# Two-layer token mixer with MLP, gated embeddings and RMS norms

A Trainium2 kernel in raw Bass for eight cores, and a series of changes to it. Each change is traced through the code, then its result is given.

`build` records the work of five engines through `P.op`, which keeps for each buffer the tokens of its last writer and of its readers and turns them into semaphore waits, which `replay` emits with the programs. Tokens are split into four prompt tiles of 512 columns and one sample tile of 128; each layer projects, pools and convolves them, adds residuals, and runs an MLP and a gate. The tensor engine accumulates into eight PSUM banks handed out in rotation by `next_bank`, which skips `reserved` ones, while weight blocks stream into nine ring slots through `first_blocks` and `ws_pump`. A `Norm` sums squares on the tensor engine, applies Ln and Exp with scale -0.5 on ACT in the PSUM bank, and multiplies on DVE in `apply`; the agenda `A` spaces these steps in issue order. In the final norm of tile 3, three of the eight blocks are instead multiplied on Pool from a copy of the scale in `Z_T`.

## The inputs

The reference program's inputs, by name, type and shape, before any split over the cores:

~~~text
x_prompt: float32 [8, 2048, 1024]
x_sample: float32 [128, 8, 1024]
state_pool: float32 [2, 128, 15, 512]
state_conv: float32 [2, 128, 2, 512]
p_prompt: float32 [2, 8, 2048, 256]
p_sample: float32 [2, 128, 8, 256]
norm_mix: float32 [2, 1024]
w_in: float32 [2, 1024, 2048]
pool_w: float32 [2, 4, 128, 128]
pool_scale: float32 [2, 512]
conv_w: float32 [2, 3, 512]
conv_b: float32 [2, 512]
w_out: float32 [2, 1024, 1024]
norm_mlp: float32 [2, 1024]
w_up: float32 [2, 1024, 4096]
w_down: float32 [2, 4096, 1024]
norm_ple: float32 [2, 1024]
w_ple_gate: float32 [2, 1024, 1024]
w_ple_proj: float32 [2, 256, 1024]
norm_f: float32 [1024]
~~~

## The kernel

This version passes the check below. Parts that the changes do not touch are left out, as marked.

~~~python
import numpy as np
from contextlib import ExitStack
import concourse.bass as bass
import concourse.mybir as mybir
from concourse.bass_utils import run_bass_kernel_spmd
F32 = mybir.dt.float32
BF16 = mybir.dt.bfloat16
AF = mybir.ActivationFunctionType
ALU = mybir.AluOpType
NCORES = 8
D = 1024
KT = 8
SEQ = 2048
NS = 128
NSEQ = 16
DSEQ = 8
DEPTH = 2
DFF = 4096
PLE = 256
EPS = 1e-6
POOL_BUF = 15
CONV_BUF = 2
HE = POOL_BUF + 1
ER = POOL_BUF + DSEQ
CR = CONV_BUF + DSEQ
TW = [512, 512, 512, 512, 128]
TOFF = [0, 512, 1024, 1536, 2048]
NTOK = SEQ + NS
NT = 5
SMP = 4
NSLOT = 9
V_NMIX, V_NMLP, V_NPLE, V_NF, V_PSC, V_CW, V_CB = 0, 16, 32, 48, 56, 64, 88
NVEC = 96
class Ch:
    def __init__(self, name):
        self.name = name
        self.count = 0
        self.sem = None
class Buf:
    __slots__ = ("w", "r", "arena")
    def __init__(self, arena=False):
        self.w = {}
        self.r = {}
        self.arena = arena
def _merge(dst, src):
    for c, v in src.items():
        if dst.get(c, 0) < v:
            dst[c] = v
class Prog:
    ENGS = ["pe", "act", "dve", "pool", "sp"]
    def __init__(self):
        self.engs = {n: Ch(n) for n in self.ENGS}
        self.progs = {n: [] for n in self.ENGS}
        self.waited = {n: {} for n in self.ENGS}
        self.chans = []
        self.barrier = {}
        self.arena_bufs = []
    def chan(self, name):
        c = Ch(name)
        self.chans.append(c)
        return c
    def abuf(self):
        b = Buf(arena=True)
        self.arena_bufs.append(b)
        return b
    def stage_barrier(self):
        for b in self.arena_bufs:
            _merge(self.barrier, b.w)
            _merge(self.barrier, b.r)
    def op(self, eng, fn, reads=(), writes=(), signal=True, chan=None):
        need = {}
        for b in reads:
            _merge(need, b.w)
        for b in writes:
            _merge(need, b.w)
            _merge(need, b.r)
            if b.arena:
                _merge(need, self.barrier)
        waits = []
        wd = self.waited[eng]
        pe_ch = self.engs["pe"]
        for c, v in need.items():
            if eng == "pe" and c is pe_ch:
                continue
            if wd.get(c, 0) < v:
                waits.append((c, v))
                wd[c] = v
        if chan is not None:
            chan.count += 16
            tok = {chan: chan.count}
            sig = (chan, 16)
        else:
            ch = self.engs[eng]
            tok = {ch: ch.count + 1}
            if signal:
                ch.count += 1
                sig = (ch, 1)
            else:
                sig = None
        self.progs[eng].append((waits, fn, sig))
        for b in reads:
            _merge(b.r, tok)
        for b in writes:
            b.w = dict(tok)
            b.r = {}
        return tok
class Agenda:
    def __init__(self):
        self.now = 0.0
        self.items = []
        self.n = 0
    def after(self, ahead, fn):
        self.n += 1
        self.items.append((self.now + ahead, self.n, fn))
    def advance(self, by):
        to = self.now + by
        while self.items:
            it = min(self.items, key=lambda z: (z[0], z[1]))
            if it[0] > to:
                break
            self.items.remove(it)
            self.now = it[0]
            it[2]()
        self.now = to
    def drain(self):
        while self.items:
            it = min(self.items, key=lambda z: (z[0], z[1]))
            self.items.remove(it)
            self.now = max(self.now, it[0])
            it[2]()
def build():
    nc = bass.Bass("TRN2", target_bir_lowering=False)
    dt_in = lambda name, shape: nc.dram_tensor(name, shape, F32, kind="ExternalInput").ap()
    dt_out = lambda name, shape: nc.dram_tensor(name, shape, F32, kind="ExternalOutput").ap()
# ... lines 135 to 153 left out
    P = Prog()
    A = Agenda()
    es = ExitStack()
    with es:
        sb = lambda name, shape, dt: es.enter_context(nc.sbuf_tensor(name, shape, dt))
# ... lines 159 to 167 left out
        EH = sb("EH", [128, 4, NSEQ * POOL_BUF], F32)
        CVH = sb("CVH", [128, DEPTH, 4, NSEQ * CONV_BUF], F32)
# ... lines 170 to 178 left out
        psum = [es.enter_context(nc.psum_tensor(f"ps{i}", [128, 512], F32)) for i in range(8)]
        af = lambda off, n: arena[:, off:off + n]
        E_T = [pE[:, i * 528:(i + 1) * 528] for i in range(4)]
        T_T = [af(0, 528), af(528, 528)]
        CV_T = [af(1056, 516), af(1572, 516)]
        Z_T = af(2088, 512)
        R_T = [af(0, 512), af(512, 512), af(1024, 512), af(1536, 512)]
        G_T = [af(0, 512), af(512, 512)]
        TMP_T = [af(1024, 512), af(1536, 512)]
# ... lines 188 to 204 left out
        CVHB = [[Buf() for _ in range(4)] for _ in range(DEPTH)]
# ... lines 206 to 208 left out
        EB = [P.abuf() for _ in range(4)]
        EhB = [P.abuf() for _ in range(4)]
        TB = [P.abuf() for _ in range(2)]
        CVB = [P.abuf() for _ in range(2)]
        CVhB = [P.abuf() for _ in range(2)]
        ZB = P.abuf()
        RB = [P.abuf() for _ in range(4)]
        GB = [P.abuf() for _ in range(2)]
        TMPB = [P.abuf() for _ in range(2)]
# ... lines 218 to 221 left out
        def rot(key, n):
            i = st[key]
            st[key] = (i + 1) % n
            return i
        def next_bank():
            while True:
                b = rot("bank", 8)
                if b not in reserved:
                    return b
# ... lines 231 to 237 left out
        def vcol(c):
            return vec[:, c:c + 1]
        wq = []
        for l in range(DEPTH):
# ... lines 242 to 246 left out
            wq += [w_ple[l]] + [w_gate[l, i] for i in range(4)]
        ws = dict(issued=0, taken=0, free=[True] * NSLOT, slot={}, limit=4)
        w_in_at = {i for i, w in enumerate(wq) if w.shape[0] == 2}
        def first_blocks():
            for cc in range(2):
                for i in range(4):
                    o = slice(cc * KT * 128, (cc + 1) * KT * 128)
                    P.op("pool", lambda e, i=i, cc=cc, o=o: e.dma_start(out=ring[:, i, o], in_=wq[i][cc]),
                         reads=[hB[1][0]] if i + cc == 0 else [], writes=[lateB[i] if cc else slotB[i]], chan=(late_ch if cc else ring_ch)[i])
            for i in range(4):
                ws["slot"][i] = i
                ws["free"][i] = False
                by_col[i] = True
            ws["issued"] = 4
        def ws_pump():
            while ws["issued"] < min(ws["limit"], len(wq)) and any(ws["free"]):
                i = ws["issued"]
                s_ = ws["free"].index(True)
                ws["slot"][i] = s_
                by_col[s_] = i in w_in_at
# ... lines 267 to 270 left out
                P.op("pool", lambda e, dst=dst, src=src: e.dma_start(out=dst, in_=src),
                     writes=[slotB[s_]] + lateB[s_:s_ + 1], chan=ring_ch[s_])
                ws["free"][s_] = False
                ws["issued"] += 1
        def ws_more(limit):
            ws["limit"] = limit
            ws_pump()
        def ws_take():
            i = ws["taken"]
            ws["taken"] += 1
            assert i < ws["issued"], "weight block not yet issued"
            return ws["slot"][i]
        def ws_free(s_):
            ws["free"][s_] = True
            ws_pump()
        def wcol(s_, cc, k):
            o = (cc * KT + k) * 128 if by_col[s_] else k * 256 + cc * 128
            return ring[:, s_, o:o + 128]
        def mm(b, o, w, lhs, lB, rhs, rB, start, stop):
            P.op("pe", lambda e: e.matmul(psum[b][:, o:o + w], lhsT=lhs, rhs=rhs, start=start, stop=stop),
                 reads=lB + rB, writes=[psB[b]], signal=stop)
        held = set()
        xn_is = [None] * NT
        def sB(s_, cc):
            return [slotB[s_]] + (lateB[s_:s_ + 1] if cc else [])
        def proj(s_, cc, act, actB, t, want=None, also=(), part=None):
            assert want is None or xn_is[t] == want, "activations not yet normalized"
            lo, tw = part or (0, TW[t])
            b = next_bank()
            for k in range(KT):
                mm(b, 0, tw, wcol(s_, cc, k), sB(s_, cc) + list(also), act[t][:, k, lo:lo + tw], [actB[k][t]], k == 0, k == KT - 1)
            return b
        def step(t, n=KT, part=None):
            A.advance(n * ((part[1] if part else TW[t]) / 2400.0 + 0.0025))
        def load_x(t, parts=2, after=()):
            src = x_s if t == SMP else x_p[t]
            n = KT // parts
            for i in range(parts):
                ks = slice(i * n, i * n + n)
                P.op("sp", lambda e, src=src, t=t, ks=ks: e.dma_start(out=h[t][:, ks, :], in_=src[:, ks, :]),
                     reads=list(after), writes=[hB[k][t] for k in range(i * n, i * n + n)], chan=x_ch[rot("x", 14)])
        P.op("pool", lambda e: e.memset(ones[:], 1.0), writes=[onesB])
        P.op("act", lambda e: e.activation(out=sqs[:, 0, 0:1], in_=ones[:, 0:1], func=AF.Square), reads=[onesB], writes=[sqsB[0]])
        P.op("sp", lambda e: e.dma_start(out=vec[:], in_=vecs), writes=[vecB], chan=misc_ch[0])
        load_x(0, 4)
        for i in range(16):
            P.op("pool", lambda e, i=i: e.memset(invcnt[:, i:i + 1], 1.0 / (i + 1)), writes=[invB])
        first_blocks()
        load_x(SMP, 1, after=[slotB[3]])
        load_x(1, 4)
        P.op("sp", lambda e: e.dma_start(out=EH[:], in_=sp_in[0]), writes=EHB, chan=eh_ch)
        P.op("sp", lambda e: e.dma_start(out=CVH[:], in_=sc_in), writes=CVHB[0] + CVHB[1], chan=misc_ch[1])
        for t in range(2, 4):
            load_x(t)
        stage = fm_all[:, KT * TOFF[3] + 6 * 512:KT * TOFF[3] + 8 * 512].bitcast(F32)
        P.op("sp", lambda e: e.dma_start(out=stage, in_=pool_w[0].rearrange("p a b -> p (a b)")), writes=[fmB[6][3], fmB[7][3]], chan=pw_ch)
        class Norm:
            def __init__(self, t, gbase, dst, dstB, extra=(), gathered=False, part=None, head=None):
                self.t, self.gbase, self.dst, self.dstB, self.extra = t, gbase, dst, dstB, list(extra)
                self.lo, self.tw = part or (0, TW[t])
                self.head, self.waiting, self.rooted, self.ending = head, [], False, False
                self.b = None
                self.done = 0
                self.gathered = gathered and t != SMP
            def square(self, k, eng="act"):
                t, lo, tw = self.t, self.lo, self.tw
                if t == SMP:
                    q = (sqs[:, k, :], [sqsB[k]], 20 + k)
                else:
                    q = self.buffer()
                assert q[2] not in held, "squares not yet summed"
                held.add(q[2])
                if eng == "act":
                    P.op("act", lambda e: e.activation(out=q[0][:, 0:tw], in_=h[t][:, k, lo:lo + tw], func=AF.Square),
                         reads=[hB[k][t]], writes=q[1])
                else:
                    P.op("dve", lambda e: e.tensor_tensor(out=q[0], in0=h[t][:, k, :], in1=h[t][:, k, :], op=ALU.mult),
                         reads=[hB[k][t]], writes=q[1])
                return q
            def buffer(self):
                if not self.gathered:
                    return sq_bufs[rot("sq", len(sq_bufs))]
                i = sqf_free.pop(0)
                return (sqf[:, i, :], sqfB[i], i)
            def gather(self, k, q):
                if k == 0:
                    self.acc = q
                    return None
                acc = self.acc
                o = acc
                if k == KT - 1:
                    i = rot("sqa", 2)
                    o = (sqa[:, i, :], [sqaB[i]], 30 + i)
                P.op("pool", lambda e: e.tensor_tensor(out=o[0], in0=acc[0], in1=q[0], op=ALU.add),
                     reads=acc[1] + q[1], writes=o[1])
                for z in [q] + ([acc] if k == KT - 1 else []):
                    held.discard(z[2])
                    sqf_free.append(z[2])
                return o
            def stat(self, q):
                tw = self.tw
                if self.b is None:
                    self.b = next_bank()
                    reserved.add(self.b)
                n = 1 if self.gathered else KT
                b, first, last = self.b, self.done == 0, self.done == n - 1
                held.discard(q[2])
                self.done += 1
                P.op("pe", lambda e: e.matmul(psum[b][:, 0:tw], lhsT=ones[:], rhs=q[0][:, 0:tw], start=first, stop=last),
                     reads=q[1] + [onesB], writes=[psB[b]])
                if last and self.head is None:
                    self.finish()
                return last
            def finish(self):
                self.ln()
                for n in self.waiting:
                    n.ln()
                self.exp()
                for n in self.waiting:
                    n.exp()
                self.rooted = True
            def ln(self):
                b, tw = self.b, self.tw
                P.op("act", lambda e: e.activation(out=psum[b][:, 0:tw], in_=psum[b][:, 0:tw], func=AF.Ln, scale=1.0 / D, bias=EPS),
                     reads=[psB[b]], writes=[psB[b]])
            def exp(self):
                b, tw = self.b, self.tw
                if self.ending:
                    P.op("act", lambda e: e.activation(out=Z_T, in_=psum[b][:], func=AF.Exp, scale=-0.5), reads=[psB[b]], writes=[ZB])
                    self.share()
                P.op("act", lambda e: e.activation(out=psum[b][:, 0:tw], in_=psum[b][:, 0:tw], func=AF.Exp, scale=-0.5),
                     reads=[psB[b]], writes=[psB[b]])
            def share(self):
                for k in (4, 5, 6):
                    P.op("pool", lambda e, k=k: e.tensor_tensor(out=self.dst[:, k, :], in0=h[3][:, k, :], in1=Z_T, op=ALU.mult),
                         reads=[hB[k][3], ZB], writes=[self.dstB[k]])
            def apply(self, k):
                if self.ending and k in (4, 5, 6):
                    return
                t, lo, tw, b = self.t, self.lo, self.tw, self.b
                P.op("dve", lambda e: e.scalar_tensor_tensor(out=self.dst[:, k, lo:lo + tw], in0=h[t][:, k, lo:lo + tw], scalar=vcol(self.gbase + k),
                                                             in1=psum[b][:, 0:tw], op0=ALU.mult, op1=ALU.mult),
                     reads=[hB[k][t], psB[b], vecB], writes=[self.dstB[k]] + self.extra)
                if k == KT - 1:
                    A.after(9.0, lambda: reserved.discard(b))
                if k == KT - 1 and self.dst is xn[t]:
                    xn_is[t] = self.gbase
            def squares(self, lo=0, hi=KT):
                if lo == 0:
                    self.qs = []
                self.qs += [self.square(k) for k in range(lo, hi)]
            def sums(self, lo=0, hi=KT):
                for q in self.qs[lo:hi]:
                    self.stat(q)
            def applies(self):
                for k in range(KT):
                    self.apply(k)
            def whole(self, engs=("act", "dve"), fill=(0, 0, 0, 0)):
                for k in range(0, KT, 2):
                    qs = [self.square(k + i, engs[i]) for i in range(2)]
                    for q in qs:
                        self.stat(q)
                    warm(fill[k // 2])
                for k in range(KT):
                    self.apply(k)
            def follow(self, k, wait, lag, pace, then=None, gap=1.5, glag=8.7):
                def apply(i):
                    self.apply(i)
                    if i + 1 == KT and then is not None:
                        then()
                def square():
                    q = self.square(k)
                    if self.ending and k in (4, 5, 6):
                        P.op("act", lambda e: e.activation(out=h[3][:, k, :], in_=h[3][:, k, :], func=AF.Identity, scale=vcol(self.gbase + k)),
                             reads=[hB[k][3], vecB], writes=[hB[k][3]])
                    if self.gathered:
                        A.after(0.3, lambda: add(q))
                    else:
                        A.after(lag, lambda: later(q))
                def add(q):
                    o = self.gather(k, q)
                    if k == KT - 1:
                        A.after(glag, lambda: later(o))
                def applies(gap):
                    for i in range(KT):
                        A.after(gap + i * pace, lambda i=i: apply(i))
                def later(q):
                    if self.stat(q):
                        if self.head is not None:
                            assert not self.head.rooted
                            self.head.waiting.append(self)
                            self.head_applies = applies
                            return
                        applies(gap)
                        for n in self.waiting:
                            n.head_applies(gap + KT * pace)
                A.after(wait, square)
        def to_xn(t, gbase, gathered=False):
            return Norm(t, gbase, xn[t], [xnB[k][t] for k in range(KT)], gathered=gathered)
        def warm(n):
            b = next_bank()
            for i in range(n):
                P.op("pe", lambda e: e.matmul(psum[b][:, 0:128], lhsT=ones[:], rhs=ones[:], start=True, stop=True),
                     reads=[onesB], writes=[psB[b]], signal=i == n - 1)
        def lead(slots, cc, t, order=None):
            banks = [next_bank() for _ in slots]
            for i, k in order or [(i, k) for k in range(KT) for i in range(len(slots))]:
                s_, b = slots[i], banks[i]
                mm(b, 0, TW[t], wcol(s_, cc, k), sB(s_, cc), xn[t][:, k, :], [xnB[k][t]], k == 0, k == KT - 1)
            return banks
        def arrival():
            order = []
            for k in range(KT):
                order += [(0, k), (1, k)]
                if k >= 2:
                    order += [(2, i) for i in (range(3) if k == 2 else [k])]
            return order + [(3, k) for k in range(KT)]
        def u_unit(l, s_, g, t, b=None):
            b_given = b
            smp = t == SMP
            tw = TW[t]
            i = rot("e", 4)
            E = E_T[i]
# ... lines 494 to 499 left out
            else:
                P.op("pool", lambda e: e.tensor_copy(out=E[:, 0:HE], in_=carryE[:, g, :]),
                     reads=[carryEB[g]], writes=[EhB[i]])
            if b is None:
                b = proj(s_, g % 2, xn, xnB, t, V_NMIX + l * 8)
            if smp:
                tok = lambda T: T[:, 0:NSEQ * ER].rearrange("p (s r) -> p s r", r=ER)[:, :, POOL_BUF:ER]
                P.op("act", lambda e: e.activation(out=tok(E), in_=psum[b][:, 0:tw].rearrange("p (s r) -> p s r", r=DSEQ), func=AF.Copy),
                     reads=[psB[b]], writes=[EB[i]])
                P.op("pool", lambda e: e.tensor_copy(out=EH[:, g, :].rearrange("p (s r) -> p s r", r=POOL_BUF), in_=ev[:, :, DSEQ:ER]),
                     reads=[EB[i], EhB[i]], writes=[EHB[g]])
                n = NSEQ * ER
                out = fm[t][:, g, :].rearrange("p (s r) -> p s r", r=DSEQ)
            else:
                tok = lambda T: T[:, HE:HE + tw]
                P.op("act", lambda e: e.activation(out=tok(E), in_=psum[b][:, 0:tw], func=AF.Copy),
                     reads=[psB[b]], writes=[EB[i]])
                P.op("pool", lambda e: e.tensor_copy(out=carryE[:, g, :], in_=E[:, tw:tw + HE]),
                     reads=[EB[i]], writes=[carryEB[g]])
                n = HE + tw
                out = fm[t][:, g, :]
            if b_given is None:
                step(t)
            def windows():
# ... lines 524 to 541 left out
                else:
                    ti = g % 2
                    src = T_T[ti]
                    first = 0.0 if t == 0 else carryS[:, g:g + 1]
                    P.op("dve", lambda e: e.tensor_tensor_scan(out=src[:, HE:n], data0=E[:, HE:n], data1=E[:, HE - w_:n - w_], initial=first, op0=ALU.add, op1=ALU.subtract),
                         reads=srcB + ([carrySB[g]] if t else []), writes=[TB[ti]])
                    srcB = [TB[ti]]
# ... lines 549 to 558 left out
        def conv_units(l, sc, sv, sbb, j, t, windows, b=None, b2=None, b3=None, defer=False):
            smp = t == SMP
            tw = TW[t]
            b_given = b
            i = rot("cv", 2)
            CV = CV_T[i]
            if smp:
                cv3 = CV[:, 0:NSEQ * CR].rearrange("p (s r) -> p s r", r=CR)
                hist = CVH[:, l, j, :].rearrange("p (s r) -> p s r", r=CONV_BUF)
                P.op("pool", lambda e: e.tensor_copy(out=cv3[:, :, 0:CONV_BUF], in_=hist), reads=[CVHB[l][j]], writes=[CVhB[i]])
                n = NSEQ * CR
                tok = lambda T, o: T[:, 0:n].rearrange("p (s r) -> p s r", r=CR)[:, :, o:o + DSEQ]
                flat = lambda T: T.rearrange("p (s r) -> p s r", r=DSEQ)
            else:
                if t == 0:
                    P.op("pool", lambda e: e.memset(CV[:, 0:CONV_BUF], 0.0), writes=[CVhB[i]])
                else:
                    P.op("pool", lambda e: e.tensor_copy(out=CV[:, 0:CONV_BUF], in_=carryCV[:, j, :]), reads=[carryCVB[j]], writes=[CVhB[i]])
                n = CONV_BUF + tw
                tok = lambda T, o: T[:, o:o + tw]
                flat = lambda T: T
            if b is None:
                b = proj(sc, j % 2, xn, xnB, t, V_NMIX + l * 8)
            P.op("act", lambda e: e.activation(out=tok(CV, CONV_BUF), in_=flat(psum[b][:, 0:tw]), func=AF.Copy), reads=[psB[b]], writes=[CVB[i]])
            if b_given is None:
                step(t)
            if b2 is None:
                b2 = proj(sv, j % 2, xn, xnB, t, V_NMIX + l * 8)
            P.op("dve", lambda e: e.tensor_tensor(out=tok(CV, CONV_BUF), in0=tok(CV, CONV_BUF), in1=flat(psum[b2][:, 0:tw]), op=ALU.mult),
                 reads=[CVB[i], psB[b2]], writes=[CVB[i]])
            if smp:
                P.op("pool", lambda e: e.tensor_copy(out=hist, in_=cv3[:, :, DSEQ:CR]), reads=[CVB[i]], writes=[CVHB[l][j]])
            else:
                P.op("pool", lambda e: e.tensor_copy(out=carryCV[:, j, :], in_=CV[:, tw:tw + CONV_BUF]), reads=[CVB[i]], writes=[carryCVB[j]])
            m = n - CONV_BUF
            cw = V_CW + l * 12 + j
            def z_first():
                P.op("act", lambda e: e.activation(out=Z_T[:, 0:m], in_=CV[:, 2:n], func=AF.Identity, scale=vcol(cw + 8), bias=vcol(V_CB + l * 4 + j)),
                     reads=[CVB[i], CVhB[i], vecB], writes=[ZB])
            if not defer:
                z_first()
                windows()
            if b3 is None:
                step(t)
                b3 = proj(sbb, j % 2, xn, xnB, t)
                step(t)
            def z_rest():
                for o in (1, 0):
                    P.op("dve", lambda e, o=o: e.scalar_tensor_tensor(out=Z_T[:, 0:m], in0=CV[:, o:o + m], scalar=vcol(cw + 4 * o), in1=Z_T[:, 0:m],
                                                                      op0=ALU.mult, op1=ALU.add),
                         reads=[CVB[i], CVhB[i], vecB, ZB], writes=[ZB])
                P.op("dve", lambda e: e.tensor_tensor(out=flat(fm[t][:, 4 + j, :]), in0=tok(Z_T, 0), in1=flat(psum[b3][:, 0:tw]), op=ALU.mult),
                     reads=[ZB, psB[b3]], writes=[fmB[4 + j][t]])
            if defer:
                reserved.add(b3)
                return [z_first, windows, z_rest, lambda: reserved.discard(b3)]
            z_rest()
        def in_proj(l):
            for half in range(2):
                su, sc, sv, sb_ = [ws_take() for _ in range(4)]
                gs = [2 * half, 2 * half + 1]
                groups = [[0, SMP], [1], [2], [3]]
                if l == 0 and half == 0:
                    groups = []
                    slots = (su, sc, sv, sb_)
                    warm(56)
                    to_xn(0, V_NMIX).whole(fill=(8, 8, 8, 30))
                    banks = lead(slots, 0, 0, arrival())
                    conv_units(l, sc, sv, sb_, 0, 0, u_unit(l, su, 0, 0, banks[0]), *banks[1:])
                    nm_s, nm = to_xn(SMP, V_NMIX), to_xn(1, V_NMIX)
                    def between(norm, win, squares):
                        if squares:
                            norm.sums()
                        norm.applies()
                        win()
                    u_unit(l, su, 1, 0)()
                    nm_s.squares()
                    conv_units(l, sc, sv, sb_, 1, 0, lambda: between(nm_s, lambda: None, True))
                    nm.squares(0, 4)
                    late = conv_units(l, sc, sv, sb_, 0, SMP, u_unit(l, su, 0, SMP), defer=True)
                    nm.squares(4, 8)
                    nm.sums(0, 4)
                    late += conv_units(l, sc, sv, sb_, 1, SMP, u_unit(l, su, 1, SMP), defer=True)
                    nm.sums(4, 8)
                    warm(24)
                    nm.applies()
                    for t in (1, 2, 3):
                        nm = to_xn(t + 1, V_NMIX) if t < 3 else None
                        if nm:
                            nm.squares()
                        banks = lead(slots, 0, t)
                        if t == 1:
                            ws_more(6)
                        for fn in late:
                            fn()
                        late = []
                        conv_units(l, sc, sv, sb_, 0, t, u_unit(l, su, 0, t, banks[0]), *banks[1:])
                        win = u_unit(l, su, 1, t)
                        if nm:
                            nm.sums()
                            conv_units(l, sc, sv, sb_, 1, t, lambda: between(nm, win, False))
                        else:
                            conv_units(l, sc, sv, sb_, 1, t, win)
                        if t == 1:
                            scale_pool_w_first()
                            ws_more(len(wq))
                    del sq_bufs[6:]
                    st["sq"] = 0
                for grp in groups:
                    if half == 1 and grp == [2]:
                        fold(l)
                    for g in gs:
                        wins = [u_unit(l, su, g, t) for t in grp]
                        for t, win in zip(grp, wins):
                            conv_units(l, sc, sv, sb_, g, t, win)
                for s_ in (su, sc, sv, sb_):
                    ws_free(s_)
            P.op("sp", lambda e: e.dma_start(out=npp[l], in_=carryE[:, :, 1:POOL_BUF + 1]), reads=carryEB, chan=st_ch[0])
            P.op("sp", lambda e: e.dma_start(out=ncp[l], in_=carryCV[:]), reads=carryCVB, chan=st_ch[1])
            P.op("sp", lambda e: e.dma_start(out=nps[l], in_=EH[:]), reads=EHB, chan=st_ch[2])
            P.op("sp", lambda e: e.dma_start(out=ncs[l], in_=CVH[:, l]), reads=CVHB[l], chan=st_ch[3])
            if l + 1 < DEPTH:
                P.op("sp", lambda e: e.dma_start(out=EH[:], in_=sp_in[l + 1]), writes=EHB, chan=eh_ch)
        so = []
        def scale_pool_w_first():
            scale_pool_w(0, stage, [fmB[6][3], fmB[7][3]])
        def scale_pool_w(l, src, srcB):
            for g in range(4):
                P.op("dve", lambda e, g=g: e.tensor_scalar(out=pwb[:, g, :], in0=src[:, g * 128:(g + 1) * 128], scalar1=vcol(V_PSC + l * 4 + g), scalar2=0.5 if g == 0 else 1.0, op0=ALU.mult, op1=ALU.mult),
                     reads=srcB + [vecB], writes=[pwbB])
        def load_pool_w(l):
            P.op("sp", lambda e: e.dma_start(out=Z_T, in_=pool_w[l].rearrange("p a b -> p (a b)")), writes=[ZB], chan=pw_ch)
            scale_pool_w(l, Z_T, [ZB])
        def fold(l):
            so[:] = [ws_take() for _ in range(4)]
            def fold_mm(i):
                s_ = so[i]
                for gp in range(2):
                    b = next_bank()
                    for gg in range(2):
                        g = 2 * gp + gg
                        P.op("pe", lambda e, b=b, g=g, gg=gg: e.matmul(psum[b][:, gg * 256:gg * 256 + 256], lhsT=pwb[:, g, :], rhs=ring[:, s_, g * 256:g * 256 + 256], start=True, stop=True),
                             reads=[pwbB, slotB[s_]], writes=[psB[b]], signal=(gg == 1))
                    P.op("act", lambda e, b=b, gp=gp: e.activation(out=ring[:, s_, gp * 512:gp * 512 + 512], in_=psum[b][:], func=AF.Copy),
                         reads=[psB[b]], writes=[foldB[i]])
            for i in range(4):
                A.after(2.0 + 2.5 * i, lambda i=i: fold_mm(i))
        def res_unit(s_, cc, c, t, also=()):
            b = proj(s_, cc, fm, fmB, t, also=also)
            tw = TW[t]
            P.op("dve", lambda e: e.tensor_tensor(out=h[t][:, c, :], in0=h[t][:, c, :], in1=psum[b][:, 0:tw], op=ALU.add),
                 reads=[psB[b], hB[c][t]], writes=[hB[c][t]])
        def res_tiles(slots, gbase, folded, pace3=0.6):
            for grp in ([0, SMP], [1], [2], [3]):
                nms = [(t, to_xn(t, gbase, True)) for t in grp]
                for c in range(KT):
                    for t, nm in nms:
                        res_unit(slots[c // 2], c % 2, c, t, [foldB[c // 2]] if folded else [])
                        nm.follow(c, 0.0, 5.0, pace3 if t == 3 else 1.0)
                        step(t)
                    if grp == [3] and c % 2:
                        ws_free(slots[c // 2])
        def up_unit(l, s_, cc, c, t):
            b = proj(s_, cc, xn, xnB, t, V_NMLP + l * 8)
            tw = TW[t]
            i = rot("r", 4)
            P.op("act", lambda e: e.activation(out=R_T[i][:, 0:tw], in_=psum[b][:, 0:tw], func=AF.Relu), reads=[psB[b]], writes=[RB[i]])
            P.op("dve", lambda e: e.tensor_tensor(out=fm[t][:, c, :], in0=R_T[i][:, 0:tw], in1=R_T[i][:, 0:tw], op=ALU.mult),
                 reads=[RB[i]], writes=[fmB[c][t]])
            step(t)
        def gate_unit(l, s_, cc, sp_, c, t, part=None, on_pool=False):
            lo, tw = part or (0, TW[t])
            b1 = proj(s_, cc, xn, xnB, t, V_NPLE + l * 8, part=part)
            b2 = next_bank()
            for kk in range(2):
                mm(b2, 0, tw, ring[:, sp_, kk * D + c * 128:kk * D + c * 128 + 128], [slotB[sp_]],
                   pT[:, kk, TOFF[t] + lo:TOFF[t] + lo + tw], [pTB], kk == 0, kk == 1)
            i = rot("g", 2)
            P.op("act", lambda e: e.activation(out=G_T[i][:, 0:tw], in_=psum[b1][:, 0:tw], func=AF.Sigmoid), reads=[psB[b1]], writes=[GB[i]])
            if on_pool:
                j = rot("tmp", 2)
                tmp, tmpB, eng = TMP_T[j][:, 0:tw], TMPB[j], "pool"
            else:
                tmp, tmpB, eng = psum[b2][:, 0:tw], psB[b2], "dve"
            P.op("dve", lambda e: e.tensor_tensor(out=tmp, in0=G_T[i][:, 0:tw], in1=psum[b2][:, 0:tw], op=ALU.mult),
                 reads=[GB[i], psB[b2]], writes=[tmpB])
            P.op(eng, lambda e: e.tensor_tensor(out=h[t][:, c, lo:lo + tw], in0=h[t][:, c, lo:lo + tw], in1=tmp, op=ALU.add),
                 reads=[tmpB, hB[c][t]], writes=[hB[c][t]])
        def store_y(t):
            i = 2 if t == SMP else t % 2
            dst = y_s if t == SMP else y_p[t]
            n = 2 if t == 3 else 4
            for lo in range(0, KT, n):
                ks = slice(lo, lo + n)
                P.op("sp", lambda e, ks=ks: e.dma_start(out=dst[:, ks, :], in_=yt[i][:, ks, 0:TW[t]]),
                     reads=ytB[i][ks], chan=y_ch[2 * t + lo // n])
        def final_norm(t, head):
            i = 2 if t == SMP else t % 2
            extra = [xnB[k][0] for k in range(KT)] if t == SMP else [fmB[k][t2] for k in range(KT) for t2 in range(NT)] if t < 2 else ()
            nm = Norm(t, V_NF, yt[i], ytB[i], extra=extra, gathered=t < 3, head=head)
            nm.ending = t == 3
            return nm
        def gate_follow(nm, t, c, last):
            if not last:
                nm.follow(c, 3.0, 4.5, 0.9 if t == SMP else 2.0)
            else:
                nm.follow(c, 3.0, 4.5, 0.5 if t == SMP else 1.0, lambda: store_y(t), glag=6.0)
                if t == 3 and c == KT - 1:
                    P.op("act", lambda e: e.activation(out=sqs[:, 0, 0:1], in_=ones[:, 0:1], func=AF.Ln), reads=[onesB], writes=[sqsB[0]])
        for l in range(DEPTH):
# ... lines 769 to 825 left out
        for c in all_ch:
            c.sem = es.enter_context(nc.semaphore(c.name))
        block = es.enter_context(nc.Block())
        def replay(name, e, tail=()):
            for waits, fn, sig in P.progs[name]:
                for c, v in waits:
                    e.wait_ge(c.sem, v)
                ins = fn(e)
                if sig is not None:
                    ins.then_inc(sig[0].sem, sig[1])
            for c, v in tail:
                e.wait_ge(c.sem, v)
        @block.tensor
        def _(e):
            replay("pe", e)
        @block.scalar
        def _(e):
            replay("act", e)
        @block.vector
        def _(e):
            replay("dve", e)
        @block.gpsimd
        def _(e):
            replay("pool", e)
        @block.sync
        def _(e):
            replay("sp", e, tail=final_waits)
    return nc
_NC = None
def kernel(x_prompt, x_sample, state_pool, state_conv, p_prompt, p_sample,
# ... lines 856 to 859 left out
    if _NC is None:
        _NC = build()
# ... lines 862 to 866 left out
    def blocks(w):
        w = f(w)
        l, kk, n = w.shape
        w = w.reshape(l, kk // 1024, KT, 128, n // 256, 256)
        return f(w.transpose(0, 1, 4, 3, 2, 5).reshape(l, kk // 1024 * (n // 256), 128, KT, 256))
# ... lines 872 to 889 left out
    R = res.results
# ... lines 891 to 900 left out
~~~

## The check

Each version is built for the chip and then run in the instruction-level simulator with its race detector on. The run must end, and the outputs must be finite and agree with the reference within bounds. A version can fail by a data race (a PSUM bank conflict among them), a semaphore race, a deadlock, NaN or inf, wrong values, a read of memory that it has not written, or a refusal by the build. The simulator fills memory that was never written with NaN and refuses most reads of bytes that still belong to an earlier tile.

## Change 1, to the kernel above

~~~diff
--- before.py
+++ after.py
@@ -405,7 +405,7 @@
                     P.op("pool", lambda e, k=k: e.tensor_tensor(out=self.dst[:, k, :], in0=h[3][:, k, :], in1=Z_T, op=ALU.mult),
                          reads=[hB[k][3], ZB], writes=[self.dstB[k]])
             def apply(self, k):
-                if self.ending and k in (4, 5, 6):
+                if self.ending and k in (5, 6):
                     return
                 t, lo, tw, b = self.t, self.lo, self.tw, self.b
                 P.op("dve", lambda e: e.scalar_tensor_tensor(out=self.dst[:, k, lo:lo + tw], in0=h[t][:, k, lo:lo + tw], scalar=vcol(self.gbase + k),
@@ -440,7 +440,7 @@
                         then()
                 def square():
                     q = self.square(k)
-                    if self.ending and k in (4, 5, 6):
+                    if self.ending and k in (5, 6):
                         P.op("act", lambda e: e.activation(out=h[3][:, k, :], in_=h[3][:, k, :], func=AF.Identity, scale=vcol(self.gbase + k)),
                              reads=[hB[k][3], vecB], writes=[hB[k][3]])
                     if self.gathered:
~~~

The change drops block 4 from the skip in `apply` and from the Identity pre-scale in `square`, leaving 5 and 6 in both, while `share` still covers 4, 5 and 6. Two things are to be checked: whether the last write to `self.dst[:, 4, :]` before `store_y` carries the `vcol(self.gbase + 4)` gain exactly once, and whether `dstB[4]` orders the Pool write against the DVE write.

`follow` now runs `square` for block 4 with no Identity behind it, so `h[3][:, 4, :]` carries no gain. When `finish` reaches `exp`, ACT fills `Z_T` and `share` has Pool write `self.dst[:, 4, :]` as `h` times `Z_T`, again without gain. `applies` only schedules `apply` through `A.after`, so `apply(4)` is recorded later. It passes the skip, and DVE writes the block as `h` times `vcol(self.gbase + 4)` times `psum[b]`. The last write has the gain once. Blocks 5 and 6 take theirs from the Identity, and `apply` returns for them.

Pool's token stands in `dstB[4].w`. `apply(4)` lists `self.dstB[k]` under `writes`, so `P.op` makes DVE wait for Pool. `b.w = dict(tok)` then leaves DVE's token, and `store_y`, called after `apply(7)`, waits for that one.

On the bank, the in-place Exp is the last writer, and through `psB[b].r` it waits for the `Z_T` Exp. DVE's wait for it covers both ACT accesses.

Verdict: it passes the check.

Result: the version passed the check.

## Change 2, on top of change 1

~~~diff
--- before.py
+++ after.py
@@ -395,13 +395,13 @@
                      reads=[psB[b]], writes=[psB[b]])
             def exp(self):
                 b, tw = self.b, self.tw
-                if self.ending:
-                    P.op("act", lambda e: e.activation(out=Z_T, in_=psum[b][:], func=AF.Exp, scale=-0.5), reads=[psB[b]], writes=[ZB])
-                    self.share()
                 P.op("act", lambda e: e.activation(out=psum[b][:, 0:tw], in_=psum[b][:, 0:tw], func=AF.Exp, scale=-0.5),
                      reads=[psB[b]], writes=[psB[b]])
+                if self.ending:
+                    P.op("act", lambda e: e.activation(out=Z_T, in_=psum[b][:], func=AF.Copy), reads=[psB[b]], writes=[ZB])
+                    self.share()
             def share(self):
-                for k in (4, 5, 6):
+                for k in (5, 6):
                     P.op("pool", lambda e, k=k: e.tensor_tensor(out=self.dst[:, k, :], in0=h[3][:, k, :], in1=Z_T, op=ALU.mult),
                          reads=[hB[k][3], ZB], writes=[self.dstB[k]])
             def apply(self, k):
~~~

The change moves the in-place Exp ahead of the `Z_T` fill, which becomes a Copy of `psum[b]`, and narrows `share` to blocks 5 and 6. Two things are to be checked: whether `Z_T` holds the exponentiated scale when `share` multiplies by it, with `psB[b]` and `ZB` carrying the order, and whether `share`, `apply` and the Identity pre-scale together give every block one write and one gain.

The in-place Exp writes `psB[b]`, and the Copy lists `psB[b]` under `reads`, so ACT waits for its own Exp before copying. Pool's `share` reads `ZB`, whose writer is the Copy. `Z_T` therefore holds the exponentiated scale when Pool multiplies.

The Copy's token, one past the Exp's, is kept in just two places: `psB[b].r` and `ZB.w`. `apply(0)` on DVE also lists `psB[b]` under `reads`, and for reads `P.op` merges only `b.w`, which is the Exp's token. `ZB` is not in its lists, and `share` writes only `dstB[5]` and `dstB[6]`, so no wait comes through Pool either. DVE may read `psum[b]` while ACT still copies it, both over 512 columns and 128 partitions. The Trainium skill's PSUM page says that two engines in one bank and quadrant collide, reads against reads included.

The blocks themselves are in order: 5 and 6 get the Identity and `share`, the other six one `apply`. The first unordered pair is the Copy and `apply(0)` on that bank.

Verdict: it fails with a data race.

Result: the version failed with a data race.

~~~text
PsumBankConflict: PSUM bank conflict (core 0): DVE READ(ps2) and the earlier Activation READ(ps2) both use PSUM bank 2, partitions 0-31, and nothing orders them: the earlier instruction is Activation instruction #887 and engine DVE is only synchronized with Activation instructions through #886. Two engines may not access one 2048-byte PSUM bank within the same 32-partition quadrant at the same time, reads included and whether or not their bytes overlap (here partitions 0-127 on Activation and 0-127 on DVE): the bank is one single-ported RAM per partition and the hardware does not arbitrate. On trn2 the NEFF runs to completion and NRT reports TRAINIUM_NC_ERROR_TYPE_PSUM_COLLISION (NRT_EXEC_COMPLETED_WITH_ERR, code 1004), a colliding read can return corrupted data and a colliding Activation or DVE write is mostly dropped; measured for every pairing of a PE write, an Activation read or write and a DVE read or write in one block, clean across quadrants and across banks. Order the two with a semaphore wait, or put them on different banks. (neuron-cc's scheduler fences such pairs, in a pass concourse does not run; Tile serializes the accesses to each PSUM bank.)
[cut]
~~~

## Change 3, to the kernel above

~~~diff
--- before.py
+++ after.py
@@ -623,44 +623,34 @@
                     slots = (su, sc, sv, sb_)
                     warm(56)
                     to_xn(0, V_NMIX).whole(fill=(8, 8, 8, 30))
-                    banks = lead(slots, 0, 0, arrival())
+                    banks = lead(slots, 0, 0)
                     conv_units(l, sc, sv, sb_, 0, 0, u_unit(l, su, 0, 0, banks[0]), *banks[1:])
-                    nm_s, nm = to_xn(SMP, V_NMIX), to_xn(1, V_NMIX)
-                    def between(norm, win, squares):
-                        if squares:
-                            norm.sums()
-                        norm.applies()
-                        win()
-                    u_unit(l, su, 1, 0)()
-                    nm_s.squares()
-                    conv_units(l, sc, sv, sb_, 1, 0, lambda: between(nm_s, lambda: None, True))
-                    nm.squares(0, 4)
-                    late = conv_units(l, sc, sv, sb_, 0, SMP, u_unit(l, su, 0, SMP), defer=True)
-                    nm.squares(4, 8)
-                    nm.sums(0, 4)
-                    late += conv_units(l, sc, sv, sb_, 1, SMP, u_unit(l, su, 1, SMP), defer=True)
-                    nm.sums(4, 8)
-                    warm(24)
+                    conv_units(l, sc, sv, sb_, 1, 0, u_unit(l, su, 1, 0))
+                    nm = to_xn(SMP, V_NMIX)
+                    nm.squares()
+                    nm.sums()
                     nm.applies()
+                    late = []
+                    for g in gs:
+                        late += conv_units(l, sc, sv, sb_, g, SMP, u_unit(l, su, g, SMP), defer=True)
+                    to_xn(1, V_NMIX).whole(("act", "act"), (8, 8, 8, 24))
                     for t in (1, 2, 3):
+                        banks = lead(slots, 0, t)
+                        for fn in late:
+                            fn()
+                        late = []
                         nm = to_xn(t + 1, V_NMIX) if t < 3 else None
                         if nm:
                             nm.squares()
-                        banks = lead(slots, 0, t)
-                        if t == 1:
-                            ws_more(6)
-                        for fn in late:
-                            fn()
-                        late = []
+                            nm.sums()
                         conv_units(l, sc, sv, sb_, 0, t, u_unit(l, su, 0, t, banks[0]), *banks[1:])
-                        win = u_unit(l, su, 1, t)
                         if nm:
-                            nm.sums()
-                            conv_units(l, sc, sv, sb_, 1, t, lambda: between(nm, win, False))
-                        else:
-                            conv_units(l, sc, sv, sb_, 1, t, win)
+                            nm.applies()
+                        conv_units(l, sc, sv, sb_, 1, t, u_unit(l, su, 1, t))
                         if t == 1:
                             scale_pool_w_first()
+                            ws_more(6)
+                        if t == 2:
                             ws_more(len(wq))
                     del sq_bufs[6:]
                     st["sq"] = 0
~~~

The change reorders the first half of layer 0's `in_proj`: default `lead` order, sample norm and units regrouped, the next tile's `sums` and `applies` moved earlier, and `ws_more` calls later. Two things are to be checked: whether the bank `nm.sums()` takes from `next_bank` is never one of the unreserved `banks` that `conv_units` has yet to read, and whether every `ws_take` finds its block issued.

Call the bank that `warm(56)` takes 0 and count the printed `next_bank` calls. Tile 0's norm reserves 1 and the sample norm 7. The deferred sample units reserve 4 and 1 as `b3`; bank 1 is free again by then, since four full `step`s of 1.73 and five sample `step`s of 0.45 pass the 9.0 delay. Tile 1's norm reserves 2.

For tile 1, `lead` skips 1, 2, 4 and 7 and takes 3, 5, 6, 0. The `late` functions read and release 4 and 1, and `nm.sums()` gets 1. For tile 2, with 1 and 2 reserved, `lead` takes 7, 0, 3, 4 and `nm.sums()` gets 5. Tile 3 has no `nm`. No pending bank is handed out again.

`first_blocks` issues blocks 0 to 3, which the first half takes. Of nine slots five stay free: `ws_more(6)` issues 4 and 5, and `ws_more(len(wq))` issues 6 to 8. The second half takes 4 to 7, all issued, and the four `ws_free` calls before it pump 9 to 12, so the blocks 8 to 11 that `fold` takes are issued too.

Verdict: it passes the check.

Result: the version passed the check.

## Change 4, on top of change 1

~~~diff
--- before.py
+++ after.py
@@ -395,13 +395,13 @@
                      reads=[psB[b]], writes=[psB[b]])
             def exp(self):
                 b, tw = self.b, self.tw
-                if self.ending:
-                    P.op("act", lambda e: e.activation(out=Z_T, in_=psum[b][:], func=AF.Exp, scale=-0.5), reads=[psB[b]], writes=[ZB])
-                    self.share()
                 P.op("act", lambda e: e.activation(out=psum[b][:, 0:tw], in_=psum[b][:, 0:tw], func=AF.Exp, scale=-0.5),
                      reads=[psB[b]], writes=[psB[b]])
+                if self.ending:
+                    P.op("act", lambda e: e.activation(out=Z_T, in_=psum[b][:], func=AF.Copy), reads=[psB[b]], writes=[ZB])
+                    self.share()
             def share(self):
-                for k in (4, 5, 6):
+                for k in (5, 6):
                     P.op("pool", lambda e, k=k: e.tensor_tensor(out=self.dst[:, k, :], in0=h[3][:, k, :], in1=Z_T, op=ALU.mult),
                          reads=[hB[k][3], ZB], writes=[self.dstB[k]])
             def apply(self, k):
@@ -440,7 +440,7 @@
                         then()
                 def square():
                     q = self.square(k)
-                    if self.ending and k in (5, 6):
+                    if self.ending and k in (4, 5, 6):
                         P.op("act", lambda e: e.activation(out=h[3][:, k, :], in_=h[3][:, k, :], func=AF.Identity, scale=vcol(self.gbase + k)),
                              reads=[hB[k][3], vecB], writes=[hB[k][3]])
                     if self.gathered:
~~~

The change puts the in-place Exp first, fills `Z_T` by a Copy of `psum[b]`, narrows `share` to blocks 5 and 6, and extends the Identity pre-scale in `square` to 4, 5 and 6. Two things are to be checked: whether `Z_T` holds the exponentiated value when `share` reads it, and whether each block of `h[3]` receives `vcol(self.gbase + k)` exactly once on its way to `self.dst`.

ACT first writes `psum[b]` with the in-place Exp, then copies it to `Z_T`; the Copy reads `psB[b]`, so it waits for the Exp, and `share` waits for the Copy through `ZB`. The value in `Z_T` is right. The Copy's own read of the bank, however, is recorded only in `psB[b].r`. `apply(0)` on DVE reads `psB[b]` too, and `P.op` merges only `b.w` for a read, so DVE waits for the Exp and not for the Copy one count later. Its other buffers, `hB[0][3]`, `vecB` and `dstB[0]`, do not carry the Copy's token. ACT and DVE may thus read the same bank, all 128 partitions, at once, which the Trainium skill's PSUM page counts as a collision even for two reads.

Blocks 5 and 6 get one gain, from the Identity. Block 4 is a second fault: the Identity scales `h[3][:, 4, :]`, and `apply(4)`, which skips only 5 and 6, multiplies by `vcol(self.gbase + 4)` again. That would show only in the compared outputs; `apply(0)` meets the unordered bank access earlier, during the run.

Verdict: it fails with a data race.

Result: the version failed with a data race.

~~~text
PsumBankConflict: PSUM bank conflict (core 0): DVE READ(ps2) and the earlier Activation READ(ps2) both use PSUM bank 2, partitions 0-31, and nothing orders them: the earlier instruction is Activation instruction #888 and engine DVE is only synchronized with Activation instructions through #887. Two engines may not access one 2048-byte PSUM bank within the same 32-partition quadrant at the same time, reads included and whether or not their bytes overlap (here partitions 0-127 on Activation and 0-127 on DVE): the bank is one single-ported RAM per partition and the hardware does not arbitrate. On trn2 the NEFF runs to completion and NRT reports TRAINIUM_NC_ERROR_TYPE_PSUM_COLLISION (NRT_EXEC_COMPLETED_WITH_ERR, code 1004), a colliding read can return corrupted data and a colliding Activation or DVE write is mostly dropped; measured for every pairing of a PE write, an Activation read or write and a DVE read or write in one block, clean across quadrants and across banks. Order the two with a semaphore wait, or put them on different banks. (neuron-cc's scheduler fences such pairs, in a pass concourse does not run; Tile serializes the accesses to each PSUM bank.)
[cut]
~~~
